# A change to a kernel

A Trainium2 kernel in Tile for eight cores. Each change is traced through the code before it is run; then its result is given, and at the end why.

## The inputs

From the reference program:

~~~python
D_MODEL = 1024
BATCH = 1
SEQ = 256
DEPTH = 2
HEAD_DIM = 64
D_MIX = D_MODEL
GROUP_W = D_MIX // 4
N_HEADS_A = GROUP_W // HEAD_DIM
N_HEADS_B = GROUP_W // HEAD_DIM
N_GROUPS_C = 4
N_GROUPS_D = 4
MOBA_BLOCK = 256
MOBA_TOPK = 3
QBLOCK = 128
ROPE_THETA = 500000.0
ROPE_DIM = HEAD_DIM // 4
SGU_CHUNK = 128
POOL_WINDOWS = (2, 4, 8, 16)
D_FF = 2816
CONV_WIDTH = 3
DN_ALPHA = (2 * DEPTH) ** 0.25
DN_BETA = (8 * DEPTH) ** -0.25
LN_EPS = 1e-5
IN_SIZES = (GROUP_W, GROUP_W, GROUP_W, GROUP_W, GROUP_W, GROUP_W, N_HEADS_B, GROUP_W, GROUP_W, GROUP_W)
IN_SPLITS = tuple(int(s) for s in np.cumsum(IN_SIZES)[:-1])
N_IN = int(sum(IN_SIZES))
kernel_name = "hybrid_moba_fox_sgu_pool_block"
_drawn_inputs = setup_float32
def setup_float32(seed: int = 0) -> dict:
    key = jax.random.key(0)
    ks = jax.random.split(key, 20)
    L = DEPTH
    nrm = jax.random.normal
    f32 = jnp.float32
    ch = GROUP_W // N_GROUPS_D
    return {
        'x': nrm(ks[0], (BATCH, SEQ, D_MODEL), f32),
        'w_in': nrm(ks[1], (L, D_MODEL, N_IN), f32) * D_MODEL ** -0.5,
        'b_forget': 3.0 + 0.1 * nrm(ks[2], (L, N_HEADS_B), f32),
        'sgu_ln_g': 1.0 + 0.05 * nrm(ks[3], (L, GROUP_W), f32),
        'sgu_ln_b': 0.02 * nrm(ks[4], (L, GROUP_W), f32),
        'sgu_w': nrm(ks[5], (L, N_GROUPS_C, SGU_CHUNK, SGU_CHUNK), f32) * SGU_CHUNK ** -0.5,
        'sgu_b': 1.0 + 0.1 * nrm(ks[6], (L, N_GROUPS_C, SGU_CHUNK), f32),
        'pool_w': nrm(ks[7], (L, N_GROUPS_D, ch, ch), f32) * ch ** -0.5,
        'pool_scale': 1.0 + 0.1 * nrm(ks[8], (L, GROUP_W), f32),
        'w_o': nrm(ks[9], (L, D_MIX, D_MODEL), f32) * D_MIX ** -0.5 * DN_BETA,
        'ln1_g': 1.0 + 0.05 * nrm(ks[10], (L, D_MODEL), f32),
        'ln1_b': 0.02 * nrm(ks[11], (L, D_MODEL), f32),
        'w_up': nrm(ks[12], (L, D_MODEL, 2 * D_FF), f32) * D_MODEL ** -0.5,
        'conv_w': nrm(ks[13], (L, CONV_WIDTH, 2 * D_FF), f32) * CONV_WIDTH ** -0.5,
        'conv_b': 0.02 * nrm(ks[14], (L, 2 * D_FF), f32),
        'w_down': nrm(ks[15], (L, D_FF, D_MODEL), f32) * D_FF ** -0.5 * DN_BETA,
        'ln2_g': 1.0 + 0.05 * nrm(ks[16], (L, D_MODEL), f32),
        'ln2_b': 0.02 * nrm(ks[17], (L, D_MODEL), f32),
    }
def setup_float32(seed=0):
    import zlib
    import numpy as np
    out = dict(_drawn_inputs(seed))
    spreads = {}
    factors = {'b_forget': 64.0,
     'sgu_ln_g': 8.0,
     'sgu_ln_b': 33.377,
     'sgu_b': 3.328,
     'pool_scale': 2.709,
     'conv_b': 6.606}
    for name, (base, spread) in spreads.items():
        noise = np.random.default_rng([zlib.crc32(name.encode()), seed]).standard_normal(out[name].shape)
        drawn = base * np.exp(spread * noise) if base else spread * noise
        out[name] = __import__('jax').numpy.asarray(drawn.astype(out[name].dtype))
    for name, factor in factors.items():
        out[name] = (out[name] * factor).astype(out[name].dtype)
    return out
def setup_inputs():
    return {k: jnp.asarray(v).astype(jnp.bfloat16) for k, v in setup_float32(0).items()}
~~~

## The kernel

This version passes the check below. Parts that the changes do not touch are left out, as marked.

~~~python
import numpy as np
import ml_dtypes
import concourse.bass as bass
from concourse import mybir
BF = mybir.dt.bfloat16
F32 = mybir.dt.float32
ACT = mybir.ActivationFunctionType
ALU = mybir.AluOpType
AX = mybir.AxisListType
CORES = ("core_a", "core_b", "hbm")
GROUPS = [list(range(8))]
ALPHA = float(4 ** 0.25)
EPS = 1e-5
NEG = -1e30
NW = 353
NA = 224
NC = 96
CH = 352
JW = (128, 128, 96)
PE_CONV = {(0, 0), (1, 0), (2, 0), (2, 1)}
def input_shard_spec():
    return {
        "w_o": (None, None, CORES),
        "w_down": (None, None, CORES),
    }
def _constants():
# ... lines 27 to 37 left out
    for c in range(8):
# ... lines 39 to 53 left out
        ex = np.tile(np.array([[flag, -0.5, 0.125, 1.0]], np.float32), (128, 1))
        rows.append(np.concatenate([cs, ex], axis=1))
    return shared, np.stack(pools).astype(bf), np.stack(rows).astype(np.float32)
def kernel(tc, ins, outs):
    nc = tc.nc
    out = outs[0]
    V, S, T, P = nc.vector, nc.scalar, nc.tensor, nc.gpsimd
# ... lines 61 to 73 left out
    ):
        yT = [xp.tile([128, 8, 256], BF, name=f"yT{l}") for l in range(2)]
        z1 = [xp.tile([128, 8, 256], BF, name=f"z1_{l}") for l in range(2)]
        z2 = [xp.tile([128, 8, 256], BF, name=f"z2_{l}") for l in range(2)]
        aT = [[xp.tile([JW[j], 8, 256], BF, name=f"aT{l}_{j}") for j in range(3)] for l in range(2)]
        sr = [xp.tile([128, 8, 6], F32, name=f"sr{n}") for n in range(3)]
        sr += [xp.tile([128, 8, 3], F32, name=f"sr3{i}") for i in range(2)]
        bufs = yT + z1 + z2 + aT[0] + aT[1] + sr
        with tc.manual_schedule(), tc.collective(replica_groups=GROUPS, shared_outs=[b[:] for b in bufs], sems=32) as cc:
            ld = nc.sync.dma_start
            la = nc.scalar.dma_start
            def after(dma, target, why="order"):
                tc.add_manual_dep(
                    dma.ins,
                    target.ins.name,
                    mybir.DependencyInfo(mybir.DependencyClass.Sync, mybir.DependencyReason.DATA),
                    reason=why,
                )
            apid = nc.scalar.partition_id()
            gpid = nc.gpsimd.partition_id()
            x_nat = cp.tile([128, 2, 1024], BF, name="x_nat")
            idt = cp.tile([128, 128], BF, name="idt")
# ... lines 96 to 98 left out
            ident = idt[:]
            pid = nc.sync.partition_id()
            warm_t = cp.tile([128, 256], BF, name="warm_t")
            V.memset(warm_t[:], 0.0)
            vpid = nc.vector.partition_id()
            S.preload_act_table_set("natural_log_exp_and_others")
            dm = pdm.tile([128, 256], F32, tag="dm", name="dm")
            def warm(n):
                for _ in range(n):
                    T.matmul(dm[:], lhsT=warm_t[:, 0:128], rhs=warm_t[:], start=True, stop=True)
            c32 = pid * 32
            grp = pid // 2
            qoff = pid * 64 + (pid // 4) * 512
            hb = pid % 4
            W = [wp.tile([128, 8, NW], BF, name=f"w_in{l}") for l in range(2)]
            Wo = [wp.tile([128, 8, 128], BF, name=f"w_o{l}") for l in range(2)]
            Wu = [wp.tile([128, 8, 2 * CH], BF, name=f"w_up{l}") for l in range(2)]
            Wd = [wp.tile([128, 8, 3, 128], BF, name=f"w_dn{l}") for l in range(2)]
            def in_cols(p):
                q = p * 64 + (p // 4) * 512
                return (
                    (0, 64, (p // 2) * 64 + 1796),
                    (64, 32, p * 32 + 1540),
                    (224, 1, p % 4 + 1536),
                    (225, 64, q),
                    (289, 64, q + 256),
                    (96, 64, q + 512),
                    (160, 64, (p // 2) * 64 + 2052),
                )
            def load_in(l, ks, eng, p):
                w = W[l]
                wi = ins["w_in"][l].rearrange("(r p) n -> p r n", p=128)
                cols = in_cols(p)
                return [eng.dma_start(out=w[:, :, cols[k][0] : cols[k][0] + cols[k][1]], in_=wi[:, :, bass.ds(cols[k][2], cols[k][1])]) for k in ks]
            def load_o(l):
                w = Wo[l]
                wo = ins["w_o"][l]
                return [
                    ld(out=w[0:64], in_=wo[0:512].rearrange("(r p) n -> p r n", p=64)),
                    ld(out=w[64:96], in_=wo[512:768].rearrange("(r p) n -> p r n", p=32)),
                    ld(out=w[96:128], in_=wo[768:1024].rearrange("(r p) n -> p r n", p=32)),
                ]
            def load_up(l):
                w = Wu[l]
                wu = ins["w_up"][l].rearrange("(r p) n -> p r n", p=128)
                return [
                    ld(out=w[:, q : q + 4, g * CH : (g + 1) * CH], in_=wu[:, q : q + 4, bass.ds(pid * CH + g * 2816, CH)])
                    for g in range(2)
                    for q in (0, 4)
                ]
            def load_down(l):
                w = Wd[l]
                wd = ins["w_down"][l].rearrange("(r c) n -> c r n", c=CH)
                return [ld(out=w[0:n, :, j], in_=wd[128 * j : 128 * j + n]) for j, n in enumerate(JW)]
            bfh = cp.tile([128, 2, 1], BF, name="bfh")
            bfb = cp.tile([128, 2, 1], F32, name="bfb")
            P.dma_start(out=bfh[:], in_=ins["b_forget"][:, bass.ds(gpid % 4, 1)].partition_broadcast(128))
            load_in(0, (2, 3, 0, 1), nc.scalar, apid)
            load_in(0, (4,), nc.sync, pid)
            core = cp.tile([128, 132], F32, name="core")
            ld(out=core[:], in_=core_d[bass.ds(pid, 1)].rearrange("a p n -> p (a n)"))
            cs = core[:, 0:128].rearrange("p (i h n) -> p i h n", i=2, h=2)
            flag = core[:, 128:129]
            mhalf = core[:, 129:130]
            qsc = core[:, 130:132]
            cr = cp.tile([8, 2, CH], BF, name="cr")
            vr = cp.tile([64, 128], BF, name="vr")
            lngb = cp.tile([128, 2, 2, 32], BF, name="lngb")
            sgw = cp.tile([128, 2, 128], BF, name="sgw")
            bsr = cp.tile([1, 2, 128], BF, name="bsr")
            pm = cp.tile([128, 384], BF, name="pm")
            pw = cp.tile([64, 2, 32], BF, name="pw")
            sh = cp.tile([128, 512], BF, name="sh")
# ... lines 172 to 174 left out
            psh = cp.tile([32, 2], BF, name="psh")
            psc = cp.tile([32, 2], F32, name="psc")
            gB = cp.tile([128, 2, 1024], BF, name="gB")
            gO = cp.tile([128, 128], BF, name="gO")
            for n, k in enumerate(("ln1_g", "ln1_b", "ln2_g", "ln2_b")):
                P.dma_start(out=vr[16 * n : 16 * n + 16], in_=ins[k].rearrange("l (r p) -> (l r) p", p=128))
            agrp = apid // 2
            la(out=bsr[:], in_=ins["sgu_b"][:, bass.ds(agrp, 1)].rearrange("l g t -> g l t"))
            la(
                out=pw[:],
                in_=ins["pool_w"].rearrange("l g c d -> c l g d")[:, :, bass.ds(agrp, 1), bass.ds((apid % 2) * 32, 32)].rearrange("c l g d -> c l (g d)"),
            )
            la(out=psh[:], in_=ins["pool_scale"][:, bass.ds(apid * 32, 32)].rearrange("l c -> c l"))
            for k, o, n in (("conv_w", 0, 6), ("conv_b", 6, 2)):
                src = ins[k].rearrange("l t c -> (l t) c") if n == 6 else ins[k]
                P.dma_start(out=cr[o : o + n], in_=src.rearrange("a (g c) -> a g c", g=2)[:, :, bass.ds(gpid * CH, CH)])
            for n, k in enumerate(("sgu_ln_g", "sgu_ln_b")):
                P.dma_start(out=lngb[:, n], in_=ins[k][:, bass.ds(gpid * 32, 32)].partition_broadcast(128))
            ld(out=sh[:], in_=shared_d[:, 128:640])
            load_in(0, (5, 6), nc.sync, pid)
            ld(out=sgw[:], in_=ins["sgu_w"].rearrange("l g t s -> t l g s")[:, :, bass.ds(grp, 1)].rearrange("t l g s -> t l (g s)"))
            ld(out=pm[:], in_=pool_d[bass.ds(pid, 1)].rearrange("a p n -> p (a n)"))
            load_o(0)
            up0 = load_up(0)
            sem_i = [0]
            def gather(dst, src, pat="R p f -> S p R f"):
                s = cc.sems[sem_i[0]]
                sem_i[0] += 1
                inc = cc.remote_dma_broadcast_einops(dst, src, remote_sem=s, repeat=pat)
                cc.wait_inc(s, inc, acquire=[dst])
            ones = cp.tile([128, 32], BF, name="ones")
            P.memset(ones[:], 1.0)
            onesk = cp.tile([128, 2], BF, name="onesk")
            P.memset(onesk[:, 0:1], -1.0 / 1024)
            P.memset(onesk[:, 1:2], 1.0 / 1024)
            warm(11)
            xT = cp.tile([128, 8, 256], BF, name="xT")
            for i in range(2):
                p = pt.tile([128, 8, 128], BF, tag="tr", name="xtp")
                for r in range(8):
                    T.transpose(p[:, r], x_nat[:, i, r * 128 : (r + 1) * 128], ident)
                V.tensor_copy(out=xT[:, :, i * 128 : (i + 1) * 128], in_=p[:])
                warm(1)
            V.tensor_copy(out=bfb[:], in_=bfh[:])
            warm(4)
            xa = [cp.tile([128, 256], BF, name=f"xa{n}") for n in range(4)]
            VT = cp.tile([128, 64], BF, name="VT")
            own = cp.tile([128, 4, 2], F32, name="own")
            owna = cp.tile([128, 4, 2], F32, name="owna")
            CV = cp.tile([128, 3, 16], F32, name="CV")
            wT = cp.tile([128, 2, 128], BF, name="wT")
            sgt = {}
            def prep_sgu():
                sgt["p"] = pt.tile([128, 2, 128], BF, tag="tr", name="wtp")
                for l in range(2):
                    T.transpose(sgt["p"][:, l], sgw[:, l], ident)
            def prep_sgu_v():
                V.tensor_tensor(out=wT[:], in0=sgt["p"][:], in1=upper.unsqueeze(1).to_broadcast([128, 2, 128]), op=ALU.mult)
            def prep_vt():
                sgt["v"] = pt.tile([128, 64], BF, tag="tr", name="vtp")
                T.transpose(sgt["v"][:], vr[:], ident[0:64, 0:64])
            def prep_conv():
                p = sgt["c"] = pb.tile([128, 512], F32, tag="big", name="cvp")[:, 0:24].bitcast(BF).rearrange("p (j n) -> p j n", j=3)
                for j in range(3):
                    for g in range(2):
                        T.transpose(p[0 : JW[j], j, 8 * g : 8 * g + 8], cr[:, g, 128 * j : 128 * j + JW[j]], ident[0:8, 0:8])
            def prep():
                V.tensor_scalar(out=xa[0][:].unsqueeze(1), in0=xT[:, bass.ds(vpid, 1)], scalar1=ALPHA, scalar2=None, op0=ALU.mult)
                V.tensor_copy(out=own[:].unsqueeze(3), in_=VT[:].rearrange("p (n l r) -> p n l r", n=4, l=2)[:, :, :, bass.ds(vpid, 1)])
                mark = V.tensor_scalar(out=owna[:], in0=own[:], scalar1=ALPHA, scalar2=None, op0=ALU.mult)
                V.tensor_copy(out=CV[:, 0:2], in_=sgt["c"][:, 0:2])
                V.tensor_copy(out=CV[0:96, 2], in_=sgt["c"][0:96, 2])
                return mark
            def conv_p(j, g, l, t):
                return CV[0 : JW[j], j, 8 * g + 3 * l + t : 8 * g + 3 * l + t + 1]
            def conv_bias(j, g, l):
                return CV[0 : JW[j], j, 8 * g + 6 + l : 8 * g + 7 + l]
            dg = {}
            def make_diag(l, js, e):
                res = []
                for j, g in sorted(PE_CONV):
                    for t in range(3):
                        if j not in js:
                            continue
                        d = cp.tile([128, 128], BF, name=f"dg{l}{j}{g}{t}")
                        n = JW[j]
                        if e is S:
                            res.append(S.activation(out=d[0:n, 0:n], in_=ident[0:n, 0:n], func=ACT.Copy, scale=conv_p(j, g, l, t)))
                        else:
                            res.append(V.tensor_scalar(out=d[0:n, 0:n], in0=ident[0:n, 0:n], scalar1=conv_p(j, g, l, t), scalar2=None, op0=ALU.mult))
                        dg[l, j, g, t] = d
                return res
            fill = []
            def filler(n):
                for _ in range(n):
                    if fill:
                        fill.pop(0)()
                    else:
                        warm(1)
            def flush():
                while fill:
                    fill.pop(0)()
            def srow_part(o, w, a, n, base, l, late=False):
                gb = VT[:, base : base + 32].rearrange("p (t l r) -> p t l r", t=2, l=2)
                hold = {}
                def evac():
                    S.copy(out=o[:, a : a + n], in_=hold["p"][:])
                def step(r):
                    def go():
                        if r == 0:
                            hold["p"] = pb.tile([2, n], F32, tag="big", name="srp")
                        T.matmul(hold["p"][:], lhsT=gb[:, :, l, r], rhs=w[:, r, a : a + n], start=(r == 0), stop=(r == 7))
                        if r == 7 and not late:
                            evac()
                    return go
                fill.extend(step(r) for r in range(8))
                return evac
            zc = [None] * 4
            def post(zps, n, l, dst, mm, ordr=(0, 1), fills=(5, 3)):
                zc[n] = kp.tile([128, 256], BF, name="zc")
                zq = kp.tile([128, 256], BF, name="zq")
                zg = kp.tile([128, 256], BF, name="zg")
                st = kp.tile([128, 2, 3], F32, name="st")
                su = kp.tile([128, 2, 2], F32, name="su")
                gi = 0 if n % 2 == 0 else 2
                hh = [slice(i * 128, (i + 1) * 128) for i in range(2)]
                if n == 3:
                    def part(i):
                        V.tensor_scalar(out=st[:, i, 0:1], in0=su[:, i, 0:1], scalar1=-1.0 / 1024, scalar2=None, op0=ALU.mult)
                        V.tensor_scalar(out=st[:, i, 1:3], in0=su[:, i], scalar1=1.0 / 1024, scalar2=None, op0=ALU.mult)
                        gather(sr[3 + i][:], st[:, i])
                    for i, h in enumerate(hh):
                        mm(i)
                        V.tensor_tensor(out=zg[:, h], in0=zps[i], in1=gO[:], op=ALU.mult)
                        if i:
                            part(0)
                        gather(dst[:, :, h], zg[:, h])
                        S.activation(out=zc[n][:, h], in_=zps[i], func=ACT.Copy, accum_out=su[:, i, 0:1])
                        S.activation(out=zq[:, h], in_=zps[i], func=ACT.Square, accum_out=su[:, i, 1:2])
                    part(1)
                    return
                else:
                    def sq(h):
                        V.tensor_tensor(out=zq[:, h], in0=zc[n][:, h], in1=zc[n][:, h], op=ALU.mult)
                    for k, i in enumerate(ordr):
                        h = hh[i]
                        mm(i)
                        V.tensor_scalar(out=zg[:, h], in0=zps[i], scalar1=own[:, gi, l : l + 1], scalar2=None, op0=ALU.mult)
                        gather(dst[:, :, h], zg[:, h])
                        if k:
                            sq(hh[ordr[0]])
                        V.tensor_copy(out=zc[n][:, h], in_=zps[i])
                    sq(hh[ordr[1]])
                    stp = psm.tile([128, 2, 3], F32, tag="sm", name="stp")
                    filler(fills[0])
                    for k, i in enumerate(ordr):
                        h = hh[i]
                        T.matmul(stp[:, i, 0:2], lhsT=zc[n][:, h], rhs=onesk[:], start=True, stop=True)
                        T.matmul(stp[:, i, 2:3], lhsT=zq[:, h], rhs=onesk[:, 1:2], start=True, stop=True)
                        if k == 0:
                            filler(fills[1])
                    V.tensor_copy(out=st[:], in_=stp[:])
                gather(sr[n][:], st[:].rearrange("p i q -> p (i q)"))
            def stats(n):
                red = kp.tile([128, 2, 3], F32, name="red")
                V.tensor_reduce(out=red[:].rearrange("p i q -> p (i q)"), in_=sr[n][:].rearrange("p r q -> p q r"), axis=AX.X, op=ALU.add)
                var = kp.tile([128, 2], F32, name="var")
                for i in range(2):
                    V.scalar_tensor_tensor(out=var[:, i : i + 1], in0=red[:, i, 0:1], scalar=red[:, i, 1:2], in1=red[:, i, 2:3], op0=ALU.mult, op1=ALU.add)
                V.tensor_scalar(out=var[:], in0=var[:], scalar1=0.0, scalar2=EPS, op0=ALU.max, op1=ALU.add)
                lv = kp.tile([128, 2], F32, name="lv")
                S.activation(out=lv[:], in_=var[:], func=ACT.Ln)
                rs = kp.tile([128, 2], F32, name="rs")
                S.activation(out=rs[:], in_=lv[:], func=ACT.Exp, scale=-0.5)
                sb = kp.tile([128, 2, 6], BF, name="sb")
# ... lines 350 to 353 left out
                V.tensor_tensor(out=sb[:, :, 3], in0=rs[:], in1=sb[:, :, 2], op=ALU.subtract)
                return rs, sb
            def rows(sb, on_act):
                p = pt.tile([2, 256], F32, tag="tr", name="rowp")
                for i in range(2):
                    T.matmul(p[:, i * 128 : (i + 1) * 128], lhsT=sb[:, i, 0:2], rhs=ident, start=True, stop=True)
                o = kp.tile([2, 256], BF, name="rows")
                (S.copy if on_act else V.tensor_copy)(out=o[:], in_=p[:])
                return o
            def bcast_r(sb, on_act):
                p = psm.tile([128, 256], F32, tag="sm", name="bcp")
                for i in range(2):
                    h = slice(i * 128, (i + 1) * 128)
                    for q in range(2):
                        T.matmul(p[:, h], lhsT=sb[:, i, 2 + q : 3 + q].to_broadcast([128, 128]), rhs=ident, start=(q == 0), stop=(q == 1))
                rb = kp.tile([128, 256], F32, name="rb")
                (S.copy if on_act else V.tensor_copy)(out=rb[:], in_=p[:])
                return rb
            def bcast_m(sb):
                p = pt.tile([128, 256], F32, tag="tr", name="bcm")
                for i in range(2):
                    T.matmul(p[:, i * 128 : (i + 1) * 128], lhsT=sb[:, i, 4:5].to_broadcast([128, 128]), rhs=ident, start=True, stop=True)
                nb = kp.tile([128, 256], F32, name="nb")
                S.copy(out=nb[:], in_=p[:])
                return nb
            def residual(n, l, rb, nb, e=P):
                t = kp.tile([128, 256], F32, name="xt1")
                e.tensor_tensor(out=t[:], in0=zc[n][:], in1=rb[:], op=ALU.mult)
                t2 = kp.tile([128, 256], F32, name="xt2")
                e.tensor_tensor(out=t2[:], in0=t[:], in1=nb[:], op=ALU.add)
                gi = 0 if n % 2 == 0 else 2
                e.tensor_scalar(out=xa[n + 1][:], in0=t2[:], scalar1=owna[:, gi, l : l + 1], scalar2=owna[:, gi + 1, l : l + 1], op0=ALU.mult, op1=ALU.add)
            late = {}
            sIn = cp.tile([2, NW], BF, name="sIn")
            sU = [cp.tile([2, 2 * CH], BF, name=f"sU{l}") for l in range(2)]
            half = [slice(0, 128), slice(128, 256)]
            def mixer(l, xin):
                w = W[l]
                zb = [pb.tile([128, 512], F32, tag="big", name=f"zb{i}") for i in range(2)]
                za = [pb.tile([128, 512], F32, tag="big", name=f"za{i}") for i in range(2)]
                gt = kp.tile([128, 2, 96], BF, name="gt")
                f = kp.tile([128, 2], F32, name="f")
                vdb = kp.tile([128, 2, 128], BF, name="vdb")
                qkb = kp.tile([128, 2, 2, 64], BF, name="qkb")
                qkT = kp.tile([64, 2, 256], BF, name="qkT")
                bs = kp.tile([128, 2, 6], F32, name="bs")
                mv = kp.tile([128, 2, 2], F32, name="mv")
                ve = kp.tile([128, 2], F32, name="ve")
                rv = kp.tile([128, 2], F32, name="rv")
                vh = kp.tile([128, 2, 32], F32, name="vh")
                vg = kp.tile([128, 2, 32], F32, name="vg")
                vn = kp.tile([128, 2, 32], BF, name="vn")
                af = kp.tile([128, 2], F32, name="af")
                ef = kp.tile([128, 2], F32, name="ef")
                lg = kp.tile([128, 2], F32, name="lg")
                lf = kp.tile([128, 2], F32, name="lf")
                lh = kp.tile([128, 2, 2], BF, name="lh")
                def zmm(t, i, o, a, b, rr=range(8)):
                    for r in rr:
                        mm = T.matmul(t[i][:, o : o + b - a], lhsT=xin[:, r, half[i]], rhs=w[:, r, a:b], start=(r == 0), stop=(r == 7 and l == 0))
                    return mm
                def zcorr(t, i, o, a, b):
                    T.matmul(t[i][:, o : o + b - a], lhsT=mrow[:, half[i]], rhs=sIn[:, a:b], start=False, stop=True)
                def forget_a():
                    V.scalar_tensor_tensor(out=af[:], in0=f[:], scalar=-1.0, in1=f[:], op0=ALU.mult, op1=ALU.max)
                    S.activation(out=ef[:], in_=af[:], func=ACT.Exp, scale=-1.0)
                    S.activation(out=lg[:], in_=ef[:], func=ACT.Ln, bias=1.0)
                def forget_b(p=None):
                    V.scalar_tensor_tensor(out=lf[:], in0=f[:], scalar=0.0, in1=lg[:], op0=ALU.min, op1=ALU.subtract)
                    V.tensor_scalar(out=lh[:, 0], in0=lf[:], scalar1=flag, scalar2=None, op0=ALU.mult)
                    if p is not None:
                        qk_evac(0, p)
                    V.scalar_tensor_tensor(out=lh[:, 1], in0=lf[:], scalar=flag, in1=lh[:, 0], op0=ALU.mult, op1=ALU.subtract)
                def gelu():
                    for i in range(2):
                        S.activation(out=gt[:, i], in_=za[i][:, 0:96], func=ACT.Gelu, scale=r1[i])
                def gate_bn(i):
                    V.bn_stats(out=bs[:, i], in_=gt[:, i, 0:64])
                def gate_ag():
                    for i in range(2):
                        V.bn_aggr(out=mv[:, i], in_=bs[:, i])
                    V.tensor_scalar(out=ve[:], in0=mv[:, :, 1], scalar1=EPS, scalar2=None, op0=ALU.add)
                    P.tensor_tensor(out=rv[:], in0=ve[:], in1=mhalf.to_broadcast([128, 2]), op=ALU.pow)
                def gate_norm2():
                    own_c = bass.ds((gpid % 2) * 32, 32)
                    for i in range(2):
                        P.tensor_scalar(out=vh[:, i], in0=gt[:, i, own_c], scalar1=mv[:, i, 0:1], scalar2=rv[:, i : i + 1], op0=ALU.subtract, op1=ALU.mult)
                    P.tensor_tensor(out=vg[:], in0=vh[:], in1=lngb[:, 0, l].unsqueeze(1).to_broadcast([128, 2, 32]), op=ALU.mult)
                    P.tensor_tensor(out=vn[:], in0=vg[:], in1=lngb[:, 1, l].unsqueeze(1).to_broadcast([128, 2, 32]), op=ALU.add)
                def rope(i):
                    qk = zb[i][:, 1:129].rearrange("p (h d) -> p h d", h=2)
                    t1 = kp.tile([128, 2, 16], F32, name="t1")
                    t2 = kp.tile([128, 2, 16], F32, name="t2")
                    V.tensor_tensor(out=t1[:], in0=qk[:, :, 0:16], in1=cst[:, i, :, 0:16], op=ALU.mult)
                    V.tensor_tensor(out=t2[:, :, 0:8], in0=qk[:, :, 8:16], in1=cst[:, i, :, 16:24], op=ALU.mult)
                    V.tensor_tensor(out=t2[:, :, 8:16], in0=qk[:, :, 0:8], in1=cst[:, i, :, 24:32], op=ALU.mult)
                    V.tensor_tensor(out=qkb[:, i, :, 16:64], in0=qk[:, :, 16:64], in1=qk_s[i].unsqueeze(2).to_broadcast([128, 2, 48]), op=ALU.mult)
                    V.tensor_tensor(out=qkb[:, i, :, 0:16], in0=t1[:], in1=t2[:], op=ALU.add)
                def qk_trans(i):
                    qkp = pt.tile([64, 2, 128], BF, tag="tr", name="qkp")
                    for h in range(2):
                        T.transpose(qkp[:, h], qkb[:, i, h], ident)
                    return qkp
                def qk_evac(i, qkp, eng=V.tensor_copy):
                    eng(out=qkT[:, :, half[i]], in_=qkp[:])
                def vd(i):
                    src = za[i][:, NC : NC + 128]
                    if l:
                        V.tensor_scalar(out=vdb[:, i], in0=src, scalar1=r1[i], scalar2=None, op0=ALU.mult)
                    else:
                        S.copy(out=vdb[:, i], in_=src)
                cst, qk_s, r1 = cs, [qsc, qsc], [1.0, 1.0]
                uT = kp.tile([32, 256], BF, name="uT")
                pdT = kp.tile([64, 256], BF, name="pdT")
                nm = kp.tile([128, 2], F32, name="nm")
                pr = kp.tile([128, 384], BF, name="pr")
                sm = kp.tile([128, 2], F32, name="sm")
                yd = kp.tile([32, 256], BF, name="yd")
                yc = kp.tile([32, 256], BF, name="yc")
                rc = kp.tile([128, 2], F32, name="rc")
                prT = kp.tile([128, 384], BF, name="prT")
                ya = kp.tile([64, 256], BF, name="ya")
                rng = ((0, 128), (128, 384))
                ps = {}
                def u_trans():
                    ps["u"] = psm.tile([32, 2, 128], BF, tag="sm", name="up_")
                    for i in range(2):
                        T.transpose(ps["u"][:, i], gt[:, i, 64:96], ident)
                def u_evac():
                    S.copy(out=uT[:], in_=ps["u"][:].rearrange("p a b -> p (a b)"))
                def score_tiles():
                    ps[1] = pb.tile([128, 512], F32, tag="big", name="S1")[:, 0:256]
                    ps[0] = pb.tile([128, 512], F32, tag="big", name="S0")[:, 0:128]
                def bias1():
                    S1 = ps[1]
                    T.matmul(S1, lhsT=lh[:, 0, 0:1].to_broadcast([128, 128]), rhs=U2, start=True, stop=False)
                    T.matmul(S1, lhsT=lh[:, 1, 0:1].to_broadcast([128, 128]), rhs=U2, start=False, stop=False)
                    T.matmul(S1[:, 128:256], lhsT=ident, rhs=mask, start=False, stop=False)
                    for n in range(2):
                        T.matmul(S1[:, 128:256], lhsT=lh[:, n, 1:2].to_broadcast([128, 128]), rhs=U2[:, 0:128], start=False, stop=False)
                def bias0():
                    S0 = ps[0]
                    T.matmul(S0, lhsT=ident, rhs=mask, start=True, stop=False)
                    for n in range(2):
                        T.matmul(S0, lhsT=lh[:, n, 0:1].to_broadcast([128, 128]), rhs=U2[:, 0:128], start=False, stop=False)
                def qk(i):
                    n = 128 * (i + 1)
                    T.matmul(ps[i], lhsT=qkT[:, 0, half[i]], rhs=qkT[:, 1, 0:n], start=False, stop=True)
                def rmax(i):
                    V.tensor_reduce(out=nm[:, i : i + 1], in_=ps[i], axis=AX.X, op=ALU.max, negate=True)
                def expo(i):
                    a, b = rng[i]
                    S.activation(out=pr[:, a:b], in_=ps[i], func=ACT.Exp, bias=nm[:, i : i + 1], scale=1.0, accum_out=sm[:, i : i + 1])
                def norm(i):
                    a, b = rng[i]
                    V.reciprocal(out=rc[:, i : i + 1], in_=sm[:, i : i + 1])
                    V.tensor_scalar(out=pr[:, a:b], in0=pr[:, a:b], scalar1=rc[:, i : i + 1], scalar2=None, op0=ALU.mult)
                def ptrans_t(i):
                    a, b = rng[i]
                    pp = ps["p", i] = pt.tile([128, 256], BF, tag="tr", name="pp")
                    for q in range(i + 1):
                        T.transpose(pp[:, 128 * q : 128 * q + 128], pr[:, a + 128 * q : a + 128 * q + 128], ident)
                def ptrans_v(i):
                    a, b = rng[i]
                    V.tensor_copy(out=prT[:, a:b], in_=ps["p", i][:, 0 : b - a])
                def attend(i):
                    a, b = rng[i]
                    op = pt.tile([64, 128], F32, tag="tr", name="op")
                    for q in range(i + 1):
                        T.matmul(op[:], lhsT=vdb[:, q, 0:64], rhs=prT[:, a + 128 * q : a + 128 * q + 128], start=(q == 0), stop=(q == i))
                    res = V.tensor_copy(out=ya[:, half[i]], in_=op[:])
                    gather(yT[l][0:64, :, half[i]], ya[:, half[i]])
                    return res
                def pool_mm():
                    ps["d"] = pb.tile([128, 512], F32, tag="big", name="dp_")[0:64, 0:256]
                    T.matmul(ps["d"], lhsT=vdb[:, 0, 64:128], rhs=pm[:, 0:256], start=True, stop=False)
                    T.matmul(ps["d"][:, 128:256], lhsT=vdb[:, 1, 64:128], rhs=pm[:, 256:384], start=False, stop=True)
                    S.copy(out=pdT[:], in_=ps["d"])
                def pool_out():
                    dq = pb.tile([128, 512], F32, tag="big", name="dq")[0:32, 0:256]
                    T.matmul(dq, lhsT=pw[:, l], rhs=pdT[:], start=True, stop=True)
                    S.activation(out=yd[:], in_=dq, func=ACT.Copy, scale=psc[:, l : l + 1])
                    gather(yT[l][96:128], yd[:])
                def gate_mm():
                    mp = ps["m"] = psm.tile([32, 2, 128], F32, tag="sm", name="mp")
                    T.matmul(mp[:], lhsT=ones[0:1, 0:32], rhs=bsr[:, l].unsqueeze(1).to_broadcast([1, 2, 128]), start=True, stop=False)
                    for q in range(2):
                        T.matmul(mp[:, q], lhsT=vn[:, q], rhs=wT[:, l], start=False, stop=(q == 1))
                def gate_out():
                    res = V.tensor_tensor(out=yc[:], in0=ps["m"][:].rearrange("p a b -> p (a b)"), in1=uT[:], op=ALU.mult)
                    gather(yT[l][64:96], yc[:])
                    return res
                qkp = []
                def forget():
                    for i in range(2):
                        if l:
                            V.tensor_scalar(out=f[:, i : i + 1], in0=zb[i][:, 0:1], scalar1=r1[i], scalar2=bfb[:, l], op0=ALU.mult, op1=ALU.add)
                        else:
                            V.tensor_scalar(out=f[:, i : i + 1], in0=zb[i][:, 0:1], scalar1=bfb[:, l], scalar2=None, op0=ALU.add)
                    forget_a()
                    S.preload_act_table_set("gelu_and_others")
                    rope(0)
                    rope(1)
                    qkp.append(qk_trans(0))
                def scores():
                    gelu()
                    S.preload_act_table_set("natural_log_exp_and_others")
                    qkp.append(qk_trans(1))
                    forget_b(qkp[0])
                    qk_evac(1, qkp[1])
                    score_tiles()
                    bias1()
                    bias0()
                    qk(1)
                    qk(0)
                    gate_bn(0)
                    gate_bn(1)
                    gate_ag()
                    gate_norm2()
                    u_trans()
                if l == 0:
                    zmm(zb, 0, 0, NA, NW)
                    zmm(zb, 1, 0, NA, NW)
                    forget()
                    for i in range(2):
                        zmm(za, i, 0, 0, NC)
                    scores()
                    for i in range(2):
                        zmm(za, i, NC, NC, NA)
                    prep_vt()
                    prep_sgu()
                    srow_part(sU[0], Wu[0], 0, CH, 0, 0)
                    srow_part(sU[0], Wu[0], CH, CH, 0, 0)
                else:
                    mms = [zmm(zb, 0, 0, NA, NW)]
                    filler(1)
                    zmm(zb, 1, 0, NA, NW)
                    flush()
                    after(load_up(1)[0], mms[0])
                    load_o(1)
                    rs, sb = stats(1)
                    late["sIn"]()
# ... lines 596 to 598 left out
                    residual(1, 0, rb1, nb1)
                    zmm(za, 0, 0, 0, NA, range(2))
                    for i in range(2):
                        zcorr(zb, i, 0, NA, NW)
                    zmm(za, 0, 0, 0, NA, range(2, 8))
                    rqk = kp.tile([128, 2, 2], F32, name="rqk")
                    V.tensor_tensor(out=rqk[:], in0=rs[:].unsqueeze(2).to_broadcast([128, 2, 2]), in1=qsc.unsqueeze(1).to_broadcast([128, 2, 2]), op=ALU.mult)
                    csr = kp.tile([128, 2, 2, 32], F32, name="csr")
                    V.tensor_tensor(out=csr[:], in0=cs, in1=rs[:].unsqueeze(2).unsqueeze(3).to_broadcast([128, 2, 2, 32]), op=ALU.mult)
                    cst, qk_s = csr[:], [rqk[:, 0], rqk[:, 1]]
                    r1 = [rs[:, i : i + 1] for i in range(2)]
                    zmm(za, 1, 0, 0, NA, range(6))
                    forget()
                    zmm(za, 1, 0, 0, NA, range(6, 8))
                    for i in range(2):
                        zcorr(za, i, 0, 0, NA)
                    scores()
                    srow_part(sU[1], Wu[1], 0, CH, 0, 1)
                    srow_part(sU[1], Wu[1], CH, CH, 0, 1)
                rmax(1)
                rmax(0)
                expo(1)
                expo(0)
                vd(0)
                vd(1)
                if l == 0:
                    S.copy(out=VT[:], in_=sgt["v"][:])
                    prep_sgu_v()
                    V.tensor_copy(out=psc[:], in_=psh[:])
                warm(5)
                pool_mm()
                u_evac()
                norm(1)
                norm(0)
                warm(2)
                ptrans_t(1)
                pool_out()
                ptrans_t(0)
                filler(1)
                ptrans_v(1)
                ptrans_v(0)
                attend(1)
                last = attend(0)
                gate_mm()
                gt_op = gate_out()
                if l == 0:
                    after(up0[2], last)
                    prep_conv()
                else:
                    filler(9)
                if l == 0:
                    prep()
                    after(load_in(1, (1, 2), nc.sync, pid)[0], make_diag(0, (0, 1), V)[2])
                    filler(8)
                    make_diag(0, (2,), S)
                zps = [pb.tile([128, 512], F32, tag="big", name="zo")[:, 0:128] for i in range(2)]
                def mm(i):
                    for r in range(8):
                        T.matmul(zps[i], lhsT=Wo[l][:, r], rhs=yT[l][:, r, half[i]], start=(r == 0), stop=False)
                    T.matmul(zps[i], lhsT=ident, rhs=xa[2 * l][:, half[i]], start=False, stop=True)
                post(zps, 2 * l, l, z1[l], mm, (1, 0), (5, 0))
                filler(1)
            def ffn(l):
                zin = z1[l]
                wu = Wu[l]
                hp = [pb.tile([128, 2, 256], F32, tag="big", name=f"hp{j}") for j in range(2)]
                hp2 = [pb.tile([128, 512], F32, tag="big", name=f"hp2{i}")[:, 0:256].rearrange("p (g t) -> p g t", g=2) for i in range(2)]
                ac = [kp.tile([128, 256], BF, name=f"ac{j}") for j in range(3)]
                hs = [[kp.tile([128, 256], BF, name=f"hs{g}") for g in range(2)] for j in range(3)]
                def up(j, g, r, h):
                    o = slice(g * CH + 128 * j, g * CH + 128 * j + JW[j])
                    if j == 2:
                        return T.matmul(hp2[h.start // 128][0 : JW[j], g], lhsT=wu[:, r, o], rhs=zin[:, r, h], start=(r == 0 and g == 0), stop=False)
                    first = r == 0 and g == 0 and (j == 1 or h.start != 0)
                    return T.matmul(hp[j][0 : JW[j], g, h], lhsT=wu[:, r, o], rhs=zin[:, r, h], start=first, stop=False)
                def corr(j, i=None):
                    for g in range(2):
                        o = slice(g * CH + 128 * j, g * CH + 128 * j + JW[j])
                        if j == 2:
                            T.matmul(hp2[i][0 : JW[j], g], lhsT=sU[l][:, o], rhs=mrow[:, half[i]], start=False, stop=(g == 1))
                        else:
                            T.matmul(hp[j][0 : JW[j], g], lhsT=sU[l][:, o], rhs=mrow[:], start=False, stop=(g == 1))
                def scale(j, a, b):
                    n = JW[j]
                    for g in (1, 0):
                        src = hp2[a // 128][0:n, g] if j == 2 else hp[j][0:n, g, a:b]
                        V.tensor_tensor(out=hs[j][g][0:n, a:b], in0=src, in1=rb[0:n, a:b], op=ALU.mult)
                def conv(j, g, a, b):
                    n = JW[j]
                    t = hs[j][g]
                    if (j, g) in PE_CONV:
                        ps = (pt.tile([128, 256], F32, tag="tr", name="cvps") if a == 0 else pb.tile([128, 256], F32, tag="big", name="cvps"))
                        T.matmul(ps[0:n, a:b], lhsT=dg[l, j, g, 2][0:n, 0:n], rhs=t[0:n, a:b], start=True, stop=False)
                        for k in (1, 0):
                            a2 = max(a, 2 - k)
                            T.matmul(ps[0:n, a2:b], lhsT=dg[l, j, g, k][0:n, 0:n], rhs=t[0:n, a2 - (2 - k) : b - (2 - k)], start=False, stop=(k == 0))
                        return ps
                    c = kp.tile([128, 256], F32, name=f"cv{j}{g}")
                    S.activation(out=c[0:n, a:b], in_=t[0:n, a:b], func=ACT.Identity, bias=conv_bias(j, g, l), scale=conv_p(j, g, l, 2))
                    for k in (1, 0):
                        a2 = max(a, 2 - k)
                        V.scalar_tensor_tensor(out=c[0:n, a2:b], in0=t[0:n, a2 - (2 - k) : b - (2 - k)], scalar=conv_p(j, g, l, k), in1=c[0:n, a2:b], op0=ALU.mult, op1=ALU.add)
                    return c
                def act(j, cg, cv, a, b):
                    n = JW[j]
                    sg = kp.tile([128, 256], BF, name="sg")
                    S.activation(out=sg[0:n, a:b], in_=cg[0:n, a:b], func=ACT.Silu, bias=conv_bias(j, 0, l) if (j, 0) in PE_CONV else 0.0)
                    if (j, 1) in PE_CONV:
                        res = V.scalar_tensor_tensor(out=ac[j][0:n, a:b], in0=cv[0:n, a:b], scalar=conv_bias(j, 1, l), in1=sg[0:n, a:b], op0=ALU.add, op1=ALU.mult)
                    else:
                        res = (P if j == 0 else V).tensor_tensor(out=ac[j][0:n, a:b], in0=cv[0:n, a:b], in1=sg[0:n, a:b], op=ALU.mult)
                    gather(aT[l][j][:, :, a:b], ac[j][0:n, a:b])
                    return res
                full = slice(0, 256)
                for h in half[::-1]:
                    for r in range(8):
                        for g in range(2):
                            mm = up(0, g, r, h)
                            if h.start and r == 0 and g == 0:
                                first = mm
                after(load_down(l)[0], first)
                if l == 0:
                    load_in(1, (0, 5, 6), nc.sync, pid)
                else:
                    ld(out=gO[:], in_=ins["ln2_g"][1:2, bass.ds(pid * 128, 128)].partition_broadcast(128).rearrange("p a d -> p (a d)"))
                    for n, k in enumerate(("ln2_g", "ln2_b")):
                        ld(out=gB[:, n], in_=ins[k][1:2].partition_broadcast(128).rearrange("p a d -> p (a d)"))
# ... lines 726 to 762 left out
                def down(j, r, i, **kw):
                    a, w = aT[l][j][:, r, half[i]], Wd[l][0 : JW[j], r, j]
                    if l == 1:
                        a, w = w, a
                    if not zd:
                        zd.extend(pb.tile([128, 512], F32, tag="big", name="zd")[:, 0:128] for _ in range(2))
                    T.matmul(zd[i], lhsT=w, rhs=a, **kw)
# ... lines 770 to 790 left out
                def mm(i):
                    for r in range(8):
                        down(2, r, i, start=False, stop=(r == 7))
# ... lines 794 to 802 left out
            U = {}
# ... lines 804 to 806 left out
            res = kp.tile([128, 2, 2, 512], BF, name="res")
            dn = kp.tile([128, 2, 2, 128], BF, name="dn")
            red = kp.tile([128, 2, 3], F32, name="fred")
            var = kp.tile([128, 2], F32, name="fvar")
            lv = kp.tile([128, 2], F32, name="flv")
            rs = kp.tile([128, 2], F32, name="frs")
            std = kp.tile([128, 2], F32, name="fstd")
            def load_z(i):
                for c in range(2):
                    U[i, c] = pb.tile([128, 512], F32, tag="big", name="fu")
                    T.matmul(r4(U[i, c][:]), lhsT=ident, rhs=zf[:, i, 4 * c : 4 * c + 4], start=True, stop=False)
            def final_stats(i):
                o = slice(i, i + 1)
                V.tensor_reduce(out=red[:, i], in_=sr[3 + i][:].rearrange("p r q -> p q r"), axis=AX.X, op=ALU.add)
                V.scalar_tensor_tensor(out=var[:, o], in0=red[:, i, 0:1], scalar=red[:, i, 1:2], in1=red[:, i, 2:3], op0=ALU.mult, op1=ALU.add)
                V.tensor_scalar(out=var[:, o], in0=var[:, o], scalar1=0.0, scalar2=EPS, op0=ALU.max, op1=ALU.add)
                V.tensor_scalar(out=dn[:, i, 0], in0=ident, scalar1=red[:, i, 0:1], scalar2=None, op0=ALU.mult)
                S.activation(out=lv[:, o], in_=var[:, o], func=ACT.Ln)
                S.activation(out=std[:, o], in_=lv[:, o], func=ACT.Exp, scale=0.5)
                S.activation(out=rs[:, o], in_=lv[:, o], func=ACT.Exp, scale=-0.5)
                S.activation(out=dn[:, i, 1], in_=ident, func=ACT.Copy, scale=std[:, o])
            def affine(i):
                for c in range(2):
                    T.matmul(U[i, c][:], lhsT=dn[:, i, 0], rhs=gB[:, 0, cols[c]], start=False, stop=(c == 0))
            def affine_b(i):
                T.matmul(U[i, 1][:], lhsT=dn[:, i, 1], rhs=gB[:, 1, cols[1]], start=False, stop=True)
            def finish(i):
                V.scalar_tensor_tensor(out=res[:, i, 0], in0=U[i, 0][:], scalar=rs[:, i : i + 1], in1=gB[:, 1, cols[0]], op0=ALU.mult, op1=ALU.add)
                S.activation(out=res[:, i, 1], in_=U[i, 1][:], func=ACT.Copy, scale=rs[:, i : i + 1])
                for c in range(2):
                    ld(out=out[0, i * 128 : (i + 1) * 128, cols[c]], in_=res[:, i, c])
# ... lines 838 to 849 left out
~~~

## The check

Each version is built for the chip and then run in the instruction-level simulator with its race detector on. The run must end, and the outputs must be finite and agree with the reference within bounds. A version can fail by a data race, a semaphore race, a deadlock, NaN or inf, wrong values, a read of memory that it has not written, or a refusal by the build. The simulator fills memory that was never written with NaN and refuses most reads of bytes that still belong to an earlier tile. Tile gives a tile its slot at its first write; tiles of one tag take their slots in the order in which the code first writes them, while other ready work may be reordered; a deadlock over slots is found when the kernel is built.

## Change 1, to the kernel above

~~~diff
--- before.py
+++ after.py
@@ -153,8 +153,8 @@
             bfh = cp.tile([128, 2, 1], BF, name="bfh")
             bfb = cp.tile([128, 2, 1], F32, name="bfb")
             P.dma_start(out=bfh[:], in_=ins["b_forget"][:, bass.ds(gpid % 4, 1)].partition_broadcast(128))
-            load_in(0, (2, 3, 0, 1), nc.scalar, apid)
-            load_in(0, (4,), nc.sync, pid)
+            load_in(0, (2, 3, 4), nc.scalar, apid)
+            load_in(0, (0, 1), nc.sync, pid)
             core = cp.tile([128, 132], F32, name="core")
             ld(out=core[:], in_=core_d[bass.ds(pid, 1)].rearrange("a p n -> p (a n)"))
             cs = core[:, 0:128].rearrange("p (i h n) -> p i h n", i=2, h=2)
@@ -315,7 +315,7 @@
                     return
                 else:
                     def sq(h):
-                        V.tensor_tensor(out=zq[:, h], in0=zc[n][:, h], in1=zc[n][:, h], op=ALU.mult)
+                        return V.tensor_tensor(out=zq[:, h], in0=zc[n][:, h], in1=zc[n][:, h], op=ALU.mult)
                     for k, i in enumerate(ordr):
                         h = hh[i]
                         mm(i)
@@ -324,7 +324,9 @@
                         if k:
                             sq(hh[ordr[0]])
                         V.tensor_copy(out=zc[n][:, h], in_=zps[i])
-                    sq(hh[ordr[1]])
+                    t = sq(hh[ordr[1]])
+                    if n == 0:
+                        after(load_in(1, (1, 2), nc.sync, pid)[0], t)
                     stp = psm.tile([128, 2, 3], F32, tag="sm", name="stp")
                     filler(fills[0])
                     for k, i in enumerate(ordr):
@@ -549,12 +551,9 @@
                         if l:
                             V.tensor_scalar(out=f[:, i : i + 1], in0=zb[i][:, 0:1], scalar1=r1[i], scalar2=bfb[:, l], op0=ALU.mult, op1=ALU.add)
                         else:
-                            V.tensor_scalar(out=f[:, i : i + 1], in0=zb[i][:, 0:1], scalar1=bfb[:, l], scalar2=None, op0=ALU.add)
+                            V.tensor_scalar(out=f[:, i : i + 1], in0=za[i][:, 300:301], scalar1=bfb[:, l], scalar2=None, op0=ALU.add)
                     forget_a()
                     S.preload_act_table_set("gelu_and_others")
-                    rope(0)
-                    rope(1)
-                    qkp.append(qk_trans(0))
                 def scores():
                     gelu()
                     S.preload_act_table_set("natural_log_exp_and_others")
@@ -572,18 +571,19 @@
                     gate_norm2()
                     u_trans()
                 if l == 0:
-                    zmm(zb, 0, 0, NA, NW)
-                    zmm(zb, 1, 0, NA, NW)
+                    for i in range(2):
+                        zmm(za, i, 300, NA, NA + 1)
                     forget()
                     for i in range(2):
+                        zmm(zb, i, 1, NA + 1, NW)
+                        rope(i)
+                    for i in range(2):
                         zmm(za, i, 0, 0, NC)
+                    qkp.append(qk_trans(0))
                     scores()
                     for i in range(2):
                         zmm(za, i, NC, NC, NA)
-                    prep_vt()
-                    prep_sgu()
-                    srow_part(sU[0], Wu[0], 0, CH, 0, 0)
-                    srow_part(sU[0], Wu[0], CH, CH, 0, 0)
+                    V.tensor_copy(out=psc[:], in_=psh[:])
                 else:
                     mms = [zmm(zb, 0, 0, NA, NW)]
                     filler(1)
@@ -609,6 +609,9 @@
                     r1 = [rs[:, i : i + 1] for i in range(2)]
                     zmm(za, 1, 0, 0, NA, range(6))
                     forget()
+                    rope(0)
+                    rope(1)
+                    qkp.append(qk_trans(0))
                     zmm(za, 1, 0, 0, NA, range(6, 8))
                     for i in range(2):
                         zcorr(za, i, 0, 0, NA)
@@ -621,16 +624,16 @@
                 expo(0)
                 vd(0)
                 vd(1)
-                if l == 0:
-                    S.copy(out=VT[:], in_=sgt["v"][:])
-                    prep_sgu_v()
-                    V.tensor_copy(out=psc[:], in_=psh[:])
                 warm(5)
                 pool_mm()
                 u_evac()
                 norm(1)
                 norm(0)
-                warm(2)
+                if l == 0:
+                    prep_sgu()
+                    prep_sgu_v()
+                else:
+                    warm(2)
                 ptrans_t(1)
                 pool_out()
                 ptrans_t(0)
@@ -643,12 +646,16 @@
                 gt_op = gate_out()
                 if l == 0:
                     after(up0[2], last)
+                    prep_vt()
+                    S.copy(out=VT[:], in_=sgt["v"][:])
+                    srow_part(sU[0], Wu[0], 0, CH, 0, 0)
+                    srow_part(sU[0], Wu[0], CH, CH, 0, 0)
                     prep_conv()
                 else:
                     filler(9)
                 if l == 0:
                     prep()
-                    after(load_in(1, (1, 2), nc.sync, pid)[0], make_diag(0, (0, 1), V)[2])
+                    make_diag(0, (0, 1), V)
                     filler(8)
                     make_diag(0, (2,), S)
                 zps = [pb.tile([128, 512], F32, tag="big", name="zo")[:, 0:128] for i in range(2)]
~~~

### Trace

1. Hunks in order.
   - Loads: `load_in(0, ...)` is now `(2, 3, 4)` on the scalar queue and `(0, 1)` on sync, into `W[0]`.
   - `sq` returns its instruction.
   - `post` issues `load_in(1, (1, 2))` when `n == 0`, ordered after the second `sq`.
   - `forget`: layer 0 reads `za[i][:, 300:301]`; both `rope` calls and `qk_trans(0)` leave the function.
   - Layer 0 matmuls: `za` column 300, then `zb` columns 1:129, then `za` 0:96. The `psc` copy comes earlier; `prep_vt`, `prep_sgu` and `srow_part` leave.
   - Layer 1: `rope` and `qk_trans(0)` follow `forget`.
   - Softmax tail: `prep_sgu`/`prep_sgu_v` replace `warm(2)` in layer 0; the `VT` copy leaves.
   - After `gate_out`: `prep_vt`, the `VT` copy and both `srow_part` calls; `make_diag` loses its `after`.

2. Does `W[0]` still get every column? `in_cols` gives index 0 columns 0:64, 1 64:96, 5 96:160, 6 160:224, 2 224, 3 225:289, 4 289:353. The calls now are 2, 3, 4 / 0, 1 / 5, 6: all seven, once each, 353 columns. The scalar calls use `apid` and the sync calls `pid`, each with its own queue's register.

3. Layer 0 forget column. `zmm(za, i, 300, NA, NA + 1)` has o=300, a=224, b=225, so it writes `t[i][:, 300:301]` from `w[:, r, 224:225]`, with start at r=0 and stop at r=7. `forget` reads `za[i][:, 300:301]`: the same column, inside the 512 of the bank. The input is PSUM, `bfb[:, l]` is SBUF and the output `f` is SBUF, legal for VectorE. `bfb` was copied before the mixer.

4. Can the later start flags in that bank spoil it? `zmm(za, i, 0, 0, NC)` has start=True into the same 2 KiB bank. By the Trainium skill's PSUM page a first matmul clears written bits over the bank and not data, and the column 300 group has already stopped, so nothing later accumulates there. Both `f` reads come before these matmuls in the code, and same-bank accesses of two engines in one tile are serialized, so the TensorE write waits for the VectorE read. The third group, columns 96:224, again starts after `gelu` has been written as a reader of 0:96. No group is open when another starts.

5. `zb` in layer 0: `zmm(zb, i, 1, NA + 1, NW)` writes columns 1 to 1+353-225=129. `rope` reads `zb[i][:, 1:129]`. Column 0 is not written now; is it still read? Only the `if l:` branch of `forget` reads `zb[i][:, 0:1]`, and layer 1 writes it by `zmm(zb, ..., 0, NA, NW)`. While VectorE runs `rope(0)`, TensorE writes `zb[1]`, another bank.

6. Tag "big" and its slots. First writes used to be zb0, zb1, za0, za1, S1, S0. They are now za0, za1, zb0, zb1, S1, S0. The pool's bufs are in left-out lines; suppose the tightest case, four. S1 needs a slot while za0 and za1 live until `vd(0)` and `vd(1)`, which are written after `expo`. Would S1 wait for za0, whose last reader stands behind `expo(1)` on the scalar queue? That would be a cycle if slots turned strictly in order. Slots are taken from a free pool, though, and zb0's last accessor is `rope(0)`, zb1's `rope(1)`; both are written before `score_tiles` and need only matmuls already issued. So S1 takes zb0's slot and S0 zb1's, with za0 and za1 filling the other two.

7. Later "big" tiles. dp_ and dq take slots after `vd` or the scores release them. New sequence: cvp, srp (g=0, in `filler(8)`), then zo for half 1, zo for half 0, then the second srp in `filler(5)`. cvp's readers in `prep` are queued on VectorE before `filler(8)` and depend on the `VT` copy and prior transposes only. The first srp is evacuated at r=7 by `S.copy`, so at the second srp only the two zo tiles may be live. It fits four.

8. Tag "tr". Order: xtp, xtp, qkp, qkp, wtp, pp(1), pp(0), op, op, vtp. With two slots pp(0) wants wtp or pp(1) freed: `prep_sgu_v` on VectorE follows `norm(0)`, which needs `expo(0)`, and nothing in that chain waits on pp. `ptrans_t(1)` takes qkp(1)'s slot after `qk_evac(1)`. vtp follows both `op` tiles, read out by `attend`'s copies. The chain has no back edge.

9. Moved producers. `wT` is written by `prep_sgu_v`; its first read is `gate_mm`, later in code. `psc` is written before `pool_out`, from `psh`, loaded on the scalar queue early. `VT` is written by `S.copy` after `gate_out`; the first reads are `prep`'s `own` and the `srow_part` steps in `filler(8)`, both later. Slicing `VT` in `srow_part` emits no instruction.

10. Fill counts, layer 0. Before: 1+8+5+0+1=15 of 16 steps popped by the end of the mixer. Now the first `filler(1)` finds an empty list and does a `warm`, so 8+5+0+1=14, leaving two steps (r=6, r=7 of g=1) rather than one. `sU[0]`'s second half was therefore unfinished here before as well, and its completion lies in the left-out part of `ffn`; whether that drains two is not printed. The helper `flush` drains whatever is left, but its call there cannot be seen.

11. Sync queue and `up0`. `up0[2]` waits for `last`, the copy of `attend(0)`. g=1 steps read `up0[2]` and `up0[3]` and now first occur in `post`, after it. The `load_in(1, (1, 2))` DMA waits for the second `sq`, which needs `zc` and the output projection: yT gathers and `Wo`. `Wo` is loaded ahead in the queue. `load_down(0)` follows it and waits for an up matmul, which needs z1, whose gathers were written before. Layer 1 columns 64:96 and 224 have no earlier reader, so the new place only delays them.

12. Layer 1: `forget`, `rope(0)`, `rope(1)`, `qk_trans(0)` keep the old instruction order; `scores` still finds `qkp[0]`. In `post`, `t` is local, and is used only when n is 0; n=2 and n=1 add no load, n=3 returns earlier. Gathers keep their number and order, so the `cc.sems` indices do not move.

13. Weighing. No printed line yields an unordered access, a missing column or a cycle. The riskiest new accesses are `za` column 300, closed by the bank-level ordering and by its read preceding the next start, and the slot order of step 6, closed by release of zb0 at `rope(0)`. The two remaining fill steps rest on unseen lines and do not carry the verdict. The forecast is a pass.

Verdict before the run: it passes the check (chance of passing: 80 in 100).

### Result

The version passed the check.

## Why change 1 passed

A near version read memory that it had not written, or went out of bounds:

~~~text
concourse.bass_interp.WorkerFailure: Worker process crashed during simulation: 1 (exit code 1), 2 (exit code 1), 3 (exit code 1), 4 (exit code 1), 5 (exit code 1), 6 (exit code 1), 7 (exit code 1), 8 (exit code 1)
Worker 1 raised RuntimeError: Attempt to read data for sbuf tensor VT_258 (id: 56) accessed memory that's uninitialized
(The other workers' errors are in this exception's `raised`, and on stderr.)
~~~

From that version to this one:

~~~diff
--- before.py
+++ after.py
@@ -585,6 +585,4 @@
                         zmm(za, i, NC, NC, NA)
                     V.tensor_copy(out=psc[:], in_=psh[:])
-                    srow_part(sU[0], Wu[0], 0, CH, 0, 0)
-                    srow_part(sU[0], Wu[0], CH, CH, 0, 0)
                 else:
                     mms = [zmm(zb, 0, 0, NA, NW)]
@@ -651,4 +649,6 @@
                     prep_vt()
                     S.copy(out=VT[:], in_=sgt["v"][:])
+                    srow_part(sU[0], Wu[0], 0, CH, 0, 0)
+                    srow_part(sU[0], Wu[0], CH, CH, 0, 0)
                     prep_conv()
                 else:
@@ -657,5 +657,5 @@
                     prep()
                     make_diag(0, (0, 1), V)
-                    filler(7)
+                    filler(8)
                     make_diag(0, (2,), S)
                 zps = [pb.tile([128, 512], F32, tag="big", name="zo")[:, 0:128] for i in range(2)]
~~~

The place most easily broken is the first read of `VT`. The change moves `S.copy(out=VT[:], in_=sgt["v"][:])` from just after `vd(1)` to after `gate_out()`. Every step queued by `srow_part` reads `VT` through `gb`, and a step runs wherever a `filler` pops it. Between the old and the new place of the copy stands `filler(1)`, after `ptrans_t(0)`.

Here both `srow_part` calls follow the copy, so in layer 0 that `filler(1)` finds `fill` empty and issues `warm(1)`. The first steps are popped by `filler(8)`, after the copy and `prep()`.

The near version queued the steps right after the `psc` copy, behind `scores()` and ahead of `filler(1)`. `filler(1)` then popped step r=0 of the first half, whose `lhsT=gb[:, :, l, r]` is `VT`, ahead of the only write. The message names `VT_258` as uninitialized; it does not name the reader, but the printed code has no other read of `VT` ahead of the copy than that matmul. Ordering follows the code: a read written before the first write has no producer to wait for.

In the kernel before the change the steps were also queued early, but the copy stood before `filler(1)` and protected them. The deciding rule comes from the code and the message. The forget column at `za` 300 also holds: `forget` reads it before the next start=True in that bank.

On a chip. No chip run of this version is shown, and a pass in the simulator leaves that open.

The trace in hindsight. The forecast was right. Steps 9 and 10 decided it together: step 9 puts the first `VT` reads after the copy, and step 10 notes that the early `filler(1)` now finds nothing to pop. The closing step nevertheless named other accesses as the riskiest. The fill count recounts to 1+8+5+0+1=15 before and 8+5+0+1=14 now, of 16. Step 6 assumed four "big" bufs, and step 8 two "tr" slots; both pool lines are left out. Step 10 left the draining of the last two steps to unseen lines. The pass settles that they are drained before `sU[0]` is used, and that the slots suffice.

To carry over. When a change moves the write of a tile that deferred `fill` steps read, find the first `filler` or `flush` that can pop such a step and check that the write stands before it.
